# A change to a kernel

A Trainium2 kernel in Tile. Each change is traced through the code before it is run; then its result is given, and at the end why.

## The inputs

From the reference program:

~~~python
D_MODEL = 1024
BATCH = 1
SEQ = 512
DEPTH = 1
DEC_BATCH = 8
DEC_SEQ = 1
PAST_LEN = 1024
PAGE_SIZE = 128
MIX_WIDTH = D_MODEL
NSA_HEADS = 8
NSA_HEAD_DIM = 64
NSA_KV_GROUPS = 2
NSA_REP = NSA_HEADS // NSA_KV_GROUPS
NSA_WIDTH = NSA_HEADS * NSA_HEAD_DIM
CMP_BLOCK = 32
CMP_STRIDE = 16
CMP_RATIO = CMP_BLOCK // CMP_STRIDE
SLC_BLOCK = 64
SLC_TOPN = 16
WINDOW = 512
Q_BLOCK = 64
HGRN_HEADS = 4
HGRN_DK = 128
HGRN_DV = 128
HGRN_WIDTH = HGRN_HEADS * HGRN_DV
HGRN_CHUNK = 16
N_GROUPS = 4
EXPERTS_PER_GROUP = 4
N_EXPERTS = N_GROUPS * EXPERTS_PER_GROUP
EXPERT_TOPK = 2
D_EXPERT = 256
NORM_EPS = 1e-6
KV_COLS = NSA_KV_GROUPS * 2 * NSA_HEAD_DIM
NSA_GATE_COLS = 3 * NSA_HEADS
HGRN_QK_COLS = HGRN_HEADS * HGRN_DK
HGRN_V_COLS = HGRN_HEADS * HGRN_DV
IN_COLS = NSA_WIDTH + 3 * KV_COLS + NSA_GATE_COLS + 2 * HGRN_QK_COLS + 2 * HGRN_V_COLS
kernel_name = 'hymba_nsa_hgrn2_hmoe_step'
~~~

The reference program's inputs, by name, type and shape:

~~~text
x_prompt: float32 [1, 512, 1024]
x_sample: float32 [8, 1, 1024]
c_prompt: float32 [1, 1024]
c_sample: float32 [8, 1024]
cache_cmp_kv: float32 [1, 80, 128, 2, 2, 64]
cache_slc_kv: float32 [1, 80, 128, 2, 2, 64]
cache_win_kv: float32 [1, 8, 512, 2, 2, 64]
state_hgrn: float32 [1, 8, 4, 128, 128]
page_table: int32 [8, 8]
w_ada: float32 [1, 1024, 6144]
b_ada: float32 [1, 6144]
g_pre_mix: float32 [1, 1024]
g_post_mix: float32 [1, 1024]
g_pre_ffn: float32 [1, 1024]
g_post_ffn: float32 [1, 1024]
w_in: float32 [1, 1024, 3352]
w_phi1: float32 [1, 2, 32, 64, 64]
b_phi1: float32 [1, 2, 64]
w_phi2: float32 [1, 2, 64, 64]
g_nsa_out: float32 [1, 512]
hgrn_lb_logits: float32 [2, 512]
g_hgrn_out: float32 [1, 4, 128]
w_out: float32 [1, 1024, 1024]
w_route_group: float32 [1, 1024, 4]
b_route_group: float32 [1, 4]
w_route_expert: float32 [1, 1024, 16]
b_route_expert: float32 [1, 16]
w_exp_gate: float32 [1, 16, 1024, 256]
w_exp_up: float32 [1, 16, 1024, 256]
w_exp_down: float32 [1, 16, 256, 1024]
~~~

## The kernel

This version passes the check below. Parts that the changes do not touch are left out, as marked.

~~~python
import itertools
import math
import contextlib
from contextlib import ExitStack
import numpy as np
import concourse.bass as bass
import concourse.tile as tile
from concourse import mybir
from concourse.masks import make_identity
F32 = mybir.dt.float32
F32R = mybir.dt.float32r
BF = mybir.dt.bfloat16
# ... lines 13 to 17 left out
PSUM = bass.MemoryType.PSUM
DRAM = bass.MemoryType.DRAM
D = 1024
T = 520
NP = 512
# ... lines 23 to 29 left out
REUSE = "tile"
# ... lines 31 to 55 left out
ENG = "aadaaaaaddddddddddddddppppppddppppppaaaaddddadaappppaaaadpddppppppppaaaadaaadddddddddpppaaapadddddpddpppd"
ORD_W = "ffhhrlhhhlrfrgggaaaaalfagfllllglalaala"
ORD_M = "GLAESSTBKSSSSGLAEFLSSTBBBBKSSSSGLAEFLSSTBKSSSSGLAEFLSSTBKSSSSGLAEFLSSTBKSSGLAEFLSSTBKSSGLAEFLSSTBKGLAEFLSSTBKSSGLAEFLSSTKSSSSGLAEFLSSTKSSSSGLAEFLSSTKSSSSGLAEFLSSTKSSSSGLAEFLSSTKSSSSGLAEFLSSTKSSSSGLAEFLSSTKSSSSGLAEFLSSTKSSSSGLAEFLSSTKGLAEFLTK"
def body(tc, I, O):
    nc = tc.nc
    es = ExitStack()
    dve, act, pool, pe, sp = nc.vector, nc.scalar, nc.gpsimd, nc.tensor, nc.sync
    def stage():
        return es.enter_context(ExitStack())
    def open_pool(name, bufs, stack, side="left"):
        return stack.enter_context(tc.tile_pool(name=name, bufs=bufs, side=side, reuse_waits=REUSE))
    psum = []
    def banks(**bufs):
# ... lines 69 to 71 left out
        psum.append((st, st.enter_context(tc.tile_pool(name=f"ps{len(bufs)}", bufs=1, space=PSUM, reuse_waits=REUSE)), bufs))
# ... lines 73 to 80 left out
    def ps_t():
        return bank("pt", 512)
    def ps_o():
        return bank("po", 512)
    def ps_f():
# ... lines 86 to 89 left out
    def split(src, hi, lo, eng=None):
        act.activation(hi, src, AF.Copy)
        (eng or dve).tensor_tensor(lo, src, hi.bitcast(F32), op=ALU.subtract)
    def en(i):
        return {"d": dve, "p": pool}[ENG[i]]
    def copied(i, dst, src):
        if ENG[i] == "a":
            act.activation(dst, src, AF.Copy)
        else:
            en(i).tensor_copy(dst, src)
    def rsq(pl, ss, scale, out=None):
# ... lines 101 to 105 left out
        dve.tensor_scalar(x, ss, scale, EPS, op0=ALU.mult, op1=ALU.add)
# ... lines 107 to 118 left out
    def rstd(ss):
        act.activation(ss, ss, AF.Sqrt, scale=1.0 / D, bias=epst[0:ss.shape[0]])
# ... lines 121 to 136 left out
    def steps(g, n):
        for _ in range(n):
            if next(g, self_end) is self_end:
                return
            yield
    cst = open_pool("cst", 1, es)
    sm = open_pool("sm", 2, es)
# ... lines 144 to 149 stand in the diff
    sp.dma_start(cT, I["cT"])
    ident = cst.tile([128, 128], F32, name="ident")
    make_identity(nc, ident)
    ones = cst.tile([128, 128], F32, name="ones")
    pool.memset(ones, 1.0)
    triu = cst.tile([128, 128], F32, name="triu")
# ... lines 156 to 164 left out
    def paged(t, j0, n, src):
        with tc.manual_schedule(engines={sp.engine}):
            _, rs = nc.values_load_multi_w_load_instructions(
                ptab[0:1, j0:j0 + n], engines=[sp.engine], min_val=0, max_val=79,
                skip_runtime_bounds_check_because="page table entries are page numbers")
            for p in range(n):
                sp.dma_start(t[:, p], I[src][bass.ds(rs[p], 1)].rearrange("o p f -> p (o f)"))
# ... lines 172 to 185 stand in the diff
        lo, hi = slice(0, 64), slice(64, 128)
        if gq == 0:
            dve.scalar_tensor_tensor(mod[hi], mod[hi], 1.0, bg[hi, 1], op0=ALU.add, op1=ALU.mult)
        elif gq == 1:
            dve.tensor_tensor(mod[lo], mod[lo], bg[lo, 1], op=ALU.mult)
        else:
            dve.scalar_tensor_tensor(mod[lo], mod[lo], 1.0, bg[lo, 1], op0=ALU.add, op1=ALU.mult)
            dve.tensor_tensor(mod[hi], mod[hi], bg[hi, 1], op=ALU.mult)
        if gq:
            sp.dma_start(MOD[gq - 1], mod)
    s_nsa = stage()
    nsa_ = open_pool("nsa_", 1, s_nsa, "right")
    mixT = [None] * 4 + [nsa_.tile([128, T], F32, name=f"mixT{f}") for f in range(4, 8)]
    msn = nsa_.tile([128, 8, 32], F32, name="msn")
    gn = nsa_.tile([128, 4], F32, name="gn")
    ssn = nsa_.tile([128, 4], F32, name="ssn")
    hsn = nsa_.tile([128, 4, 4, 8], F32, name="hsn")
    hvs = nsa_.tile([8, 512], F32, name="hvs")
    KCS = nsa_.tile([128, 8, 64], F32, name="KCS")
    VCS = nsa_.tile([128, 4, 128], F32, name="VCS")
    mx_ = open_pool("mx", 1, s_nsa, "right")
    mslot = [lambda dt, *shp, c=c: mx_.tile([128, *shp], dt, name=f"mh{c}") for c in range(4)]
    s_nb = stage()
    nso = open_pool("nso", 1, s_nb, "right")
    kvn = nso.tile([128, 2, 8], F32, name="kvn")
    qn = nso.tile([128, 4, 8], F32, name="qn")
    VN = nso.tile([8, 2, 128], F32, name="VN")
    gfn = nso.tile([24, 8], F32, name="gfn")
    at1 = open_pool("at1", 1, s_nb, "right")
# ... lines 215 to 217 left out
    def gelu2(x, u):
# ... lines 219 to 221 left out
        act.activation(u, u, AF.Tanh, scale=C1)
# ... lines 223 to 226 left out
    sp.dma_start(w1c, I["wphi"])
    w2c = pc_.tile([64, 2, 64], F32, name="w2c")
    sp.dma_start(w2c, I["wphi2"])
    b1c = pc_.tile([64, 2], F32, name="b1c")
    sp.dma_start(b1c, I["b1"])
    cw = open_pool("cw", 1, s_cw)
    cq = open_pool("cq", 2, s_cw)
    def sample_compress():
        cgs = []
        def load():
            cg = cq.tile([128, 8, 2, 8, 16], F32, name="cg", bufs=NCG)
            paged(cg.rearrange("p b k s c -> p b (k s c)"), 8 * len(cgs), 8, "cc")
            cgs.append(cg)
        for b in range(8):
# ... lines 241 to 243 left out
            p = (ps_f if b % 2 and b < FIRST else ps_o)()
# ... lines 245 to 252 left out
            for k in range(2):
                act.activation(Bs[:, k, :, 0:64].rearrange("p g (b n) -> p g b n", n=8), vw[64:128, k], AF.Copy)
# ... lines 255 to 259 left out
            p2 = ps_t()
# ... lines 261 to 265 left out
            act.activation(KCS[:, b, :], p2[:, 0:64], AF.Copy, scale=0.5)
            act.activation(VCS[pb2:pb2 + 64, b // 2, :], p2[pb2:pb2 + 64, 64:192], AF.Copy, scale=0.5)
# ... lines 268 to 270 left out
    hhi = hp.tile([128, KT, T], F32R, name="hhi")
    hlo = hp.tile([128, KT, T], F32R, name="hlo")
    mod0 = p0.tile([128, 512], F32, name="mod0")
    ssx = p0.tile([128, 5], F32, name="ssx")
    xnT = p0.tile([128, KT, T], F32, name="xnT")
    modT = p0.tile([128, 4, 4, 32], F32, name="modT")
    wr0 = pc_.tile([128, KT, 128], F32, name="wr0")
    junk = p0.tile([128, D], BF, name="junk")
    act.dma_start(ptab, I["pt"])
    act.dma_start(sel, I["sel"])
    act.dma_start(gn, I["gn"])
    pool.memset(msn, 0.0)
    def normed(t):
        n = 128 if t < 4 else 8
        xin = p0.tile([128, D], F32, name="xin", bufs=3)[:n]
        act.dma_start(xin, I["xp"][t] if t < 4 else I["xs"])
        act.activation(junk[:n], xin, AF.Square, accum_out=ssx[:n, t:t + 1])
        r = rsq(p0, ssx[:n, t:t + 1], 1.0 / D)
        dve.tensor_scalar(xin, xin, r, None, op0=ALU.mult)
        for kk in range(2):
            pt = ps_t()
            for k in range(4):
                pe.transpose(pt[:, 128 * k:128 * k + n], xin[:, (4 * kk + k) * 128:(4 * kk + k + 1) * 128], ident[:n, :n])
            src = pt.rearrange("p (k t) -> p k t", k=4)[:, :, 0:n]
            dst = xnT[:, 4 * kk:4 * kk + 4, t * 128:t * 128 + n]
            if kk:
                act.activation(dst, src, AF.Copy)
# ... lines 298 to 303 left out
    was = itertools.cycle([lambda c=c: mslot[c](F32, D) for c in range(4)] + [lambda: p0.tile([128, D], F32, name="wa", bufs=1)] * NWA)
    samples = sample_compress()
    play(ORD_A, x=all_normed(), a=ada(0, lambda: next(was)(), lambda: ps_mm()[:, 0], mod0), s=steps(samples, ORD_A.count("s")))
# ... lines 307 to 309 left out
    pt = ps_t()
    for c in range(4):
        pe.transpose(pt[:, 128 * c:128 * c + 128], mod0[:, 128 * c:128 * c + 128], ident)
    act.activation(modT, pt.rearrange("p (c q r) -> p c q r", c=4, q=4), AF.Copy)
    x = xnT[:, :, NP:T]
# ... lines 315 to 318 left out
    split(x, hhi[:, :, NP:T], hlo[:, :, NP:T])
    for k in range(KT):
        sh, g1 = (modT[:, k % 4, q + k // 4, 8:9] for q in (0, 2))
        x = xnT[:, k, 0:NP]
        act.activation(hhi[:, k, 0:NP], x, AF.Identity, scale=g1, bias=sh)
        (pool if k in POOLK else dve).tensor_scalar(x, x, g1, sh, op0=ALU.mult, op1=ALU.add)
        dve.tensor_tensor(hlo[:, k, 0:NP], x, hhi[:, k, 0:NP].bitcast(F32), op=ALU.subtract)
    s0.close()
    wip = open_pool("wip", 2, s_h, "right")
    def proj(ft, q=sp):
# ... lines 329 to 343 left out
    KA, KC, KS, QS = [], [], [], []
# ... lines 345 to 347 left out
    for g in range(2):
        KA.append(nso.tile([128, 2, 32 + 2 * NP], F32R, name=f"ka{g}"))
        KC.append(KA[g][:, :, 0:32])
        KS.append(KA[g][:, :, 32:].rearrange("p q (k b n) -> p q b k n", k=4, b=2))
    SL = [2.0 ** -(h + 1) for h in range(8)]
    GT = nso.tile([128, 4, 3, 8], F32, name="GT")
    def nsa_kv(ft):
        br, kind = ft // 2, ft % 2
        o = wip.tile([128, T], F32, name="kvt")
        act.activation(v2(o), proj(ft, act), AF.Copy)
        sp.dma_start(O["kvT"][ft], o)
        if br == 0:
            for par in range(2):
                for g in range(2):
                    src = o[64 * g:64 * g + 64, 0:NP].rearrange("p (n s r) -> p r s n", s=8, r=2)[:, par]
                    pool.tensor_copy(cp[64 * par:64 * par + 64, kind, :, g, :], src)
        elif kind == 0:
            pool.tensor_copy(kvn[:, br - 1], o[:, NP:T])
            for g in range(2):
                a, b = slice(64 * g, 64 * g + 64), slice(64 - 64 * g, 128 - 64 * g)
                src, ks = o[a, 0:NP].rearrange("p (k n) -> p k n", k=4), KS[g]
                act.activation(ks[a, 0, br - 1], src, AF.Copy)
                act.activation(ks[b, 0, br - 1], src, AF.Copy)
                dve.tensor_tensor(ks[a, 1, br - 1], src, ks[a, 0, br - 1].bitcast(F32), op=ALU.subtract)
                dve.tensor_tensor(ks[b, 1, br - 1], src, ks[a, 0, br - 1].bitcast(F32), op=ALU.subtract)
        else:
            pt = ps_t()
            for t in range(4):
                pe.transpose(pt[:, 128 * t:128 * t + 128], o[:, 128 * t:128 * t + 128], ident)
            dve.tensor_copy(VT[:, :, br - 1, :], pt.rearrange("p (t c) -> p t c", t=4))
            pt = ps_t()
            pe.transpose(pt[0:8, 0:128], o[:, NP:T], ident)
            dve.tensor_copy(VN[:, br - 1, :], pt[0:8, 0:128])
    def nsa_q(ft):
        o = wip.tile([128, T], F32, name="kvt")
        act.activation(v2(o), proj(6 + ft, act), AF.Copy, scale=-0.125)
        pool.tensor_copy(qn[:, ft], o[:, NP:T])
        for par in range(2):
            h = 2 * ft + par
            a, b = slice(64 * par, 64 * par + 64), slice(64 - 64 * par, 128 - 64 * par)
            if h % 4 == 0:
                QS.append(nso.tile([128, 4, NP], F32R, name=f"qs{h // 4}"))
            qs = QS[h // 4][:, h % 4]
            act.activation(qs[a], o[a, 0:NP], AF.Copy, scale=1.0 / SL[h])
            dve.scalar_tensor_tensor(qs[b], o[a, 0:NP], 1.0 / SL[h], qs[a].bitcast(F32), op0=ALU.mult, op1=ALU.subtract)
    def nsa_gates():
# ... lines 394 to 404 left out
        gf = wip.tile([24, T], F32, name="kvt")
        act.activation(v2(gf), p[0:24, :, 0:260], AF.Sigmoid)
        pool.tensor_copy(gfn, gf[:, NP:T])
        pt = ps_t()
        for t in range(4):
            pe.transpose(pt[:, 32 * t:32 * t + 24], gf[:, 128 * t:128 * t + 128], ident[0:24, 0:24])
        dve.tensor_copy(GT, pt[:, 0:128].rearrange("p (t c) -> p t c", t=4)[:, :, 0:24].rearrange("p t (h b) -> p t b h", b=3))
    def prompt_compress():
# ... lines 413 to 421 left out
        act.activation(Bs, p4[64:128], AF.Copy)
# ... lines 423 to 430 left out
        act.activation(kcf, p2[0:64, 0:64], AF.Copy, scale=0.5)
        for g in range(2):
            src = kcf[:, 32 * g:32 * g + 32]
            for a in (slice(0, 64), slice(64, 128)):
                act.activation(KC[g][a, 0, :], src, AF.Copy)
# ... lines 436 to 440 left out
        for hh in range(4):
            a = slice(32 * hh, 32 * hh + 32)
# ... lines 443 to 452 left out
        prompt_compress()
        yield
        for ft in range(4):
            nsa_q(ft)
            yield
    s_w1 = stage()
# ... lines 459 to 465 stand in the diff
    banks(pp=2, mm=1, pt=3, po=1)
    s_hg = stage()
    hgo = open_pool("hgo", 1, s_hg)
    hq = hgo.tile([128, 4, T], F32, name="hq")
    hl = hgo.tile([128, 4, T], F32, name="hl")
    hv = hgo.tile([128, 4, 512], F32, name="hv")
# ... lines 472 to 482 left out
    def proj_steps(ft, out):
# ... lines 484 to 490 left out
        for hf in range(2):
            c = slice(260 * hf, 260 * hf + 260)
# ... lines 493 to 500 left out
    def ahead(gens):
# ... lines 502 to 504 left out
        for g, after_ in zip(gens, gens[1:] + [None]):
            if after_ is not None:
                next(after_)
            yield from g
    def hgrn_raw():
        outs = [(14 + h, hl[:, h]) for h in range(4)] + [(10 + h, hq[:, h]) for h in range(4)] + [(18 + h, mixT[4 + h]) for h in range(4)]
        yield from ahead(proj_steps(*o) for o in outs)
    s_rw = stage()
    rw = open_pool("rw", 1, s_rw)
    tb0 = rw.tile([128, NP], F32, name="tb0")
    tc0 = rw.tile([128, 4, 32], F32, name="tc0")
    slt = rw.tile([128, 8], F32, name="slt")
    BIG = 3e34
    pool.iota(tb0, pattern=[[-1, NP]], base=384, channel_multiplier=1, allow_small_or_imprecise_dtypes=True)
    pool.affine_select(out=tb0, in_=tb0, compare_op=ALU.is_ge, fill=BIG, base=384, pattern=[[-1, NP]], channel_multiplier=1)
    pool.iota(tc0, pattern=[[128, 4], [-16, 32]], base=-31, channel_multiplier=1, allow_small_or_imprecise_dtypes=True)
    pool.affine_select(out=tc0, in_=tc0, compare_op=ALU.is_ge, fill=BIG, base=-31, pattern=[[128, 4], [-16, 32]], channel_multiplier=1)
    pool.memset(tc0[:, :, 31:32], BIG)
    for h in range(8):
        pool.memset(slt[:, h:h + 1], SL[h])
# ... lines 525 to 538 stand in the diff
        if ev[0] % 2:
            act.activation(dst, src, AF.Copy)
        else:
            dve.tensor_copy(dst, src)
# ... lines 543 to 549 stand in the diff
        qc = slice(128 * i, 128 * i + 128)
        for h in range(8):
            g = h // 4
            sv = ps_mm().rearrange("p b n -> p (b n)")
            if i == 3:
                sc = ps_t()[:, 0:32]
                outs = [sc, sv[:, 0:512], sv[:, 512:1024]]
# ... lines 557 to 567 left out
            P = rw.tile([128, 2, 4, 128], F32, name="P", bufs=2)
            jn = rw.tile([128, NP], BF, name="jn")
            for br in range(2):
                p = P[:, br, 0:i + 1]
                dve.tensor_tensor_reduce(out=p, in0=sb[:, br], in1=tb0[:, 384 - 128 * i:512].rearrange("p (k n) -> p k n", n=128),
                                         scale=SL[h], scalar=1e31, op0=ALU.add, op1=ALU.min, accum_out=M[:, 0, i, br, h:h + 1])
                if i + h + br == 0:
                    tc.keep_in_program_order(act.preload_act_table_set("natural_log_exp_and_others"))
                act.activation(jn[:, 0:128 * (i + 1)], p.rearrange("p k n -> p (k n)"), AF.Exp, scale=-1.0,
                               bias=M[:, 0, i, br, h:h + 1], accum_out=M[:, 1, i, br, h:h + 1])
            yield
        mc = rw.tile([128, 4, 8], F32, name="mc", bufs=2)
# ... lines 580 to 587 left out
        en(56 + i).tensor_tensor(x, x, mc[:, 0].unsqueeze(2).to_broadcast([128, 8, 32]), op=ALU.subtract)
        en(60 + i).tensor_tensor(x, x, slt.unsqueeze(2).to_broadcast([128, 8, 32]), op=ALU.mult)
        dve.tensor_tensor(m, m, r, op=ALU.add)
        dve.tensor_tensor(m, m, nsl.unsqueeze(1).to_broadcast([128, 2, 8]), op=ALU.mult)
        c3 = rw.tile([128, 3, 2, 8], F32, name="c3", bufs=2)
        cb_ = rw.tile([128, 2, 8], BF, name="cb_", bufs=2)
        for q in range(2):
            dve.tensor_copy(cb_, m)
            dve.tensor_copy(c3[:, q], cb_)
            dve.tensor_tensor(m, m, c3[:, q], op=ALU.subtract)
        dve.tensor_copy(c3[:, 2], m)
        act.activation(x, x, AF.Exp, scale=-1.0)
        tails.append((i, x, mc, c3))
        yield
# ... lines 602 to 610 stand in the diff
        dve.tensor_tensor(mc[:, 3], mc[:, 2], GT[:, i, 0], op=ALU.mult)
        en(64 + i).tensor_tensor(x, x, mc[:, 3].unsqueeze(2).to_broadcast([128, 8, 32]), op=ALU.mult)
        yield
        pt = ps_t()
        for g in range(2):
            pe.transpose(pt[:, 128 * g:128 * g + 128], x[:, 4 * g:4 * g + 4, :], ident)
        copied(68 + i, pcT[:, i], pt[:, 0:256].rearrange("p (g q) -> p g q", g=2))
        yield
    def all_rows():
        for i in range(4):
            yield from rows(i)
    def all_tails():
        for i in range(4):
            yield from tail(*tails[i])
# ... lines 625 to 632 left out
    sp.dma_start(ts, I["ts"])
    tw = sa.tile([128, 512], F16, name="tw")
    sp.dma_start(tw, I["tw"])
    tcs = sa.tile([128, 64], F32, name="tcs")
    sp.dma_start(tcs, I["tcs"])
    gm = sa.tile([128, 128], F32, name="gm")
    sp.dma_start(gm, I["gm"])
    jj = sa.tile([128, 2, 14], F32, name="jj")
    sp.dma_start(jj, I["jj"])
    s24 = sa.tile([24, 35], F32, name="s24")
    sp.dma_start(s24, I["s24"])
    def sample_attention():
        rg = sa.tile([24, 8, 3], F32, name="rg")
        dve.tensor_tensor(rg, gfn.unsqueeze(2).to_broadcast([24, 8, 3]), s24[:, 32:35].unsqueeze(1).to_broadcast([24, 8, 3]), op=ALU.mult)
        p = ps_t()
        for bb in range(4):
            pe.matmul(p[32 * bb:32 * bb + 32, 0:6], s24[:, 0:32],
                      rg.rearrange("p (r b) c -> p b r c", b=4)[:, bb], start=True, stop=True)
# ... lines 651 to 654 left out
        for h in range(8):
            a, d = slice(64 * (h % 2), 64 * (h % 2) + 64), slice(64 * (h // 4), 64 * (h // 4) + 64)
            act.activation(qb[d, :, h], qn[a, h // 2], AF.Copy, scale=-1.0)
        for b in range(8):
            sp.dma_start(VCS[64 * (b % 2) + 63:64 * (b % 2) + 64, b // 2, :], VN[b:b + 1, 0, :])
# ... lines 660 to 664 left out
        for r in range(2):
            p = ps_t()
            for bb in range(4):
                b = 4 * r + bb
                o = p[32 * bb:32 * bb + 32]
# ... lines 670 to 679 left out
        dve.tensor_tensor(pcs, pcs, mx[:, 1].unsqueeze(2).to_broadcast([128, 2, 64]), op=ALU.mult)
        p = ps_t()
# ... lines 682 to 688 left out
        dve.tensor_tensor(pen, s14, mx[:, 2].unsqueeze(2).to_broadcast([128, 2, 14]), op=ALU.is_equal)
        dve.tensor_tensor(pen, pen, jj, op=ALU.mult)
        dve.tensor_reduce(mx[:, 3], pen, axis=AX.X, op=ALU.max)
        dve.tensor_tensor(pen, jj, mx[:, 3].unsqueeze(2).to_broadcast([128, 2, 14]), op=ALU.is_equal)
        dve.tensor_scalar(pen, pen, -1e30, None, op0=ALU.mult)
        dve.tensor_tensor(pcd[:, :, 0], pcs, gs[:, :, 0:1].to_broadcast([128, 2, 64]), op=ALU.mult)
        for r in range(2):
            yield
            SLK, WNK, SLV, WNV = [], [], [], []
            for bb in range(4):
                b = 4 * r + bb
                t_ = mslot[bb](F32, 8, 128)
                paged(t_, 8 * b, 8, "csk")
                SLK.append(t_)
            for bb in range(4):
                b = 4 * r + bb
                w_ = sa.tile([128, 512], F32, name="wnp", bufs=4)
                sp.dma_start(w_, I["cw"][b, :, 0])
                act.activation(w_[:, 0:1], kvn[:, 1, b:b + 1], AF.Copy)
                WNK.append(w_)
            for bb in range(4):
                b = 4 * r + bb
# ... lines 711 to 716 left out
                sp.dma_start(vnr, VN[b:b + 1, 1, :])
                pool.tensor_copy(w_[0:1, 0:128], vnr)
                WNV.append(w_)
            yield
            P = sa.tile([128, 1025], F32, name="Ps", bufs=1)
            for q in range(2):
                S = ps_t()
                for bb in range(4):
                    pe.matmul(S[32 * bb:32 * bb + 32, :], qb[:, 4 * r + bb, :], SLK[bb][:, 4 * q:4 * q + 4, :], start=True, stop=True)
                dve.tensor_tensor(P[:, 512 * q:512 * q + 512], S, ts[:, 512 * q:512 * q + 512], op=ALU.add)
            W = ps_t()
            for bb in range(4):
                pe.matmul(W[32 * bb:32 * bb + 32], qb[:, 4 * r + bb, :], WNK[bb], start=True, stop=True)
            yield
            blk = P[:, 64:960].rearrange("p (j c) -> p j c", c=64)
            pool.tensor_tensor(blk, blk, pen[:, r].unsqueeze(2).to_broadcast([128, 14, 64]), op=ALU.add)
            pool.tensor_copy(P[:, 1024:1025], sn[:, r])
            m4 = sa.tile([128, 6], F32, name="m4", bufs=2)
            dve.tensor_reduce(m4[:, 0:1], P, axis=AX.X, op=ALU.max)
            Pw = sa.tile([128, 512], F32, name="Pw", bufs=1)
            dve.tensor_tensor_reduce(out=Pw, in0=W, in1=tw, scale=1.0, scalar=-1e30, op0=ALU.add, op1=ALU.max, accum_out=m4[:, 1:2])
            dve.tensor_scalar(m4[:, 0:2], m4[:, 0:2], -1.0, None, op0=ALU.mult)
            act.activation(P, P, AF.Exp, bias=m4[:, 0:1], accum_out=m4[:, 2:3])
# ... lines 740 to 743 left out
            pool.tensor_scalar(P, P, m4[:, 4:5], None, op0=ALU.mult)
            pool.tensor_scalar(Pw, Pw, m4[:, 5:6], None, op0=ALU.mult)
            pool.tensor_copy(pcd[:, r, 0, 63:64], P[:, 1024:1025])
            pool.tensor_copy(pcd[:, r, 1], pcd[:, r, 0])
            blocks = [P[:, 128 * j:128 * j + 128] for j in range(8)] + [Pw[:, 128 * j:128 * j + 128] for j in range(4)]
            blocks.append(pcd[:, r].rearrange("p a b -> p (a b)"))
            po = ps_o()
            for b0 in range(0, 13, 4):
                m = min(4, 13 - b0)
                yield
                pt = ps_t()
                for q in range(m):
                    pe.transpose(pt[:, 128 * q:128 * q + 128], blocks[b0 + q], ident)
                PTs = sa.tile([128, 4, 128], F32, name="PTs", bufs=2)
                act.activation(PTs[:, 0:m], pt[:, 0:128 * m].rearrange("p (b q) -> p b q", b=m), AF.Copy)
                yield
                for q in range(m):
                    j = b0 + q
                    for bb in range(4):
                        b = 4 * r + bb
                        bs = slice(32 * bb, 32 * bb + 32)
                        o = po[bs, 0:128]
                        if j < 8:
                            pe.matmul(o, PTs[:, q, bs], SLV[bb][:, j, :], start=(j == 0), stop=False)
                        elif j < 12:
                            pe.matmul(o, PTs[:, q, bs], WNV[bb][:, 128 * (j - 8):128 * (j - 8) + 128], start=False, stop=False)
                        else:
                            a = slice(64 * (b % 2), 64 * (b % 2) + 64)
# ... lines 772 to 774 left out
            act.activation(os_, po[:, 0:128], AF.Copy)
            pt = ps_t()
            pe.transpose(pt[:, 0:128], os_, ident)
            pv4 = pt[:, 0:128].rearrange("p (b w) -> p w b", b=4)
            for h in range(8):
                a, d = slice(64 * (h % 2), 64 * (h % 2) + 64), slice(64 * (h // 4), 64 * (h // 4) + 64)
# ... lines 781 to 784 left out
        ps = ps_t()
# ... lines 786 to 791 left out
    play(ORD_C, P=hgrn_raw(), r=all_rows(), t=all_tails(), s=sample_attention(), w=copy_windows())
# ... lines 793 to 796 left out
    hk = hmx.tile([128, 4, T], F32, name="hk")
    OC = hq[:, :, 0:NP].rearrange("p h (c v) -> p h c v", c=4)
# ... lines 799 to 805 left out
    def gated_raw():
        act.activation(hk, hl, AF.Sigmoid, scale=-1.0)
        act.activation(hl, hl, AF.Sigmoid)
        for h in range(4):
            pool.tensor_scalar(hk[:, h], hk[:, h], lbt[:, 5, h:h + 1], None, op0=ALU.mult)
            dve.tensor_scalar(hsn[:, 0, h], hl[:, h, NP:T], lbt[:, 5, h:h + 1], lbt[:, 4, h:h + 1], op0=ALU.mult, op1=ALU.add)
        yield
        act.activation(hq, hq, AF.Silu)
        for h in range(4):
            act.activation(mixT[4 + h], mixT[4 + h], AF.Silu)
        yield
        for h in range(4):
            act.activation(hl[:, h, 0:NP], hl[:, h, 0:NP], AF.Ln, scale=lbt[:, 5, h:h + 1], bias=lbt[:, 4, h:h + 1])
        pool.tensor_copy(hsn[:, 1], hk[:, :, NP:T])
        pool.tensor_copy(hsn[:, 2], hq[:, :, NP:T])
        for h in range(4):
            pool.tensor_copy(hsn[:, 3, h], mixT[4 + h][:, NP:T])
        yield
    def hgrn_values():
        kvs = [wip.tile([128, T], F32, name="kvt") for h in range(2)]
        def turned_values(h):
            o = kvs[h % 2]
            yield from proj_steps(22 + h, o)
            pt = ps_t()
            for t in range(4):
                pe.transpose(pt[:, 128 * t:128 * t + 128], o[:, 128 * t:128 * t + 128], ident)
            dve.tensor_copy(hv[:, :, 128 * h:128 * h + 128], pt.rearrange("p (t c) -> p t c", t=4))
            pt = ps_t()
            pe.transpose(pt[0:8, 0:128], o[:, NP:T], ident)
            dve.tensor_copy(hvs[:, 128 * h:128 * h + 128], pt[0:8, 0:128])
            yield
        yield from ahead(turned_values(h) for h in range(4))
    def bc(x, n=4):
        return x.unsqueeze(3).to_broadcast([128, 4, n, 32])
    def mix(h):
        pt = ps_t()
        for c in range(4):
            pe.transpose(pt[:, 128 * c:128 * c + 128], hl[:, h, 128 * c:128 * c + 128], ident)
        lt = hmx.tile([128, 4, 128], F32, name="lt")
        copied(h, lt, pt.rearrange("p (c d) -> p c d", c=4))
        yield
        pb = ps_t()
# ... lines 848 to 850 left out
        copied(4 + h, B, pb.rearrange("p (c j t) -> p c j t", c=4, j=4))
# ... lines 852 to 854 left out
        en(8 + h).tensor_tensor(dl, B, bm.unsqueeze(3).to_broadcast([128, 4, 4, 32]), op=ALU.subtract)
        sx = sxs[h % 2]
        en(12 + h).tensor_tensor(sx[:, 0], be.unsqueeze(2).to_broadcast([128, 4, 4]), bm, op=ALU.subtract)
        copied(12 + h, sx[:, 1], bm)
        for j in range(3):
            en(12 + h).tensor_tensor(sx[:, 2 + j, :, 0:3 - j], bm[:, :, j + 1:4], bm[:, :, j:j + 1].to_broadcast([128, 4, 3 - j]), op=ALU.subtract)
        copied(12 + h, sx[:, 5, 0, :], be)
        e1 = hmx.tile([128, 4, 4, 32], F32, name="e1")
        act.activation(e1, dl, AF.Exp)
        act.activation(dl, dl, AF.Exp, scale=-1.0)
# ... lines 865 to 868 left out
        q4 = hq[:, h, 0:NP].rearrange("p (c j t) -> p c j t", c=4, j=4)
        k4 = hk[:, h, 0:NP].rearrange("p (c j t) -> p c j t", c=4, j=4)
        en(16 + h).tensor_tensor(diag, q4, e1, op=ALU.mult)
        KM = hmx.tile([128, 4, 4, 32], F32, name="KM")
        en(20 + h).tensor_tensor(KM, k4, dl, op=ALU.mult)
        ks_ = hmx.tile([128, 4, 4, 32], F32, name="kst")
        en(24 + h).tensor_tensor(ks_, KM, bc(sx[:, 0]), op=ALU.mult)
        for j in range(3):
            en(28 + h).tensor_tensor(qj[:, j, :, j + 1:4, :], diag[:, :, j + 1:4, :], bc(sx[:, 2 + j, :, 0:3 - j], 3 - j), op=ALU.mult)
        QE = hmx.tile([128, 4, 4, 32], F32, name="QE")
        en(32 + h).tensor_tensor(QE, diag, bc(sx[:, 1]), op=ALU.mult)
        yield
        pt = ps_t()
        for c in range(4):
            pe.transpose(pt[:, 128 * c:128 * c + 128], ks_[:, c], ident)
        KT_ = hmx.tile([128, 4, 128], F32, name="KTt")
        copied(36 + h, KT_, pt.rearrange("p (c d) -> p c d", c=4))
        pa = ps_t()
# ... lines 887 to 890 left out
        dve.tensor_tensor(AT, pa.rearrange("p (c t) -> p c t", c=4), triu.unsqueeze(1).to_broadcast([128, 4, 128]), op=ALU.mult)
        yield
        pk = ps_f()
        for c in range(4):
            pe.matmul(pk[:, 128 * c:128 * c + 128], KT_[:, c], hv[:, c, 128 * h:128 * h + 128], start=True, stop=True)
        S = hmx.tile([128, 4, 128], F32, name="S")
        copied(40 + h, S[:, 0], pk[:, 0:128])
        for c in range(1, 4):
            dve.scalar_tensor_tensor(S[:, c], S[:, c - 1], EB[:, c:c + 1], pk[:, 128 * c:128 * c + 128], op0=ALU.mult, op1=ALU.add)
        sp.dma_start(O["ph"][:, h], S[:, 3])
        yield
        po = ps_f()
        for c in range(4):
            o = po[:, 128 * c:128 * c + 128]
            pe.matmul(o, AT[:, c], hv[:, c, 128 * h:128 * h + 128], start=True, stop=(c == 0))
            if c:
                pe.matmul(o, QE[:, c], S[:, c - 1], start=False, stop=True)
        copied(44 + h, OC[:, h], po.rearrange("p (c v) -> p c v", c=4))
        sqj = hmx.tile([128, 4, 128], F32, name="dl")
        en(48 + h).tensor_tensor(sqj, OC[:, h], OC[:, h], op=ALU.mult)
        dve.tensor_reduce(ssq[:, h], sqj, axis=AX.X, op=ALU.add)
        rh = rsq(hmx, ssq[:, h], 1.0 / 128)
        if ENG[52 + h] == "a":
            for c in range(4):
                act.activation(OC[:, h, c], OC[:, h, c], AF.Copy, scale=rh[:, c:c + 1])
        else:
            en(52 + h).tensor_tensor(OC[:, h], OC[:, h], rh.unsqueeze(2).to_broadcast([128, 4, 128]), op=ALU.mult)
        yield
        pt = ps_t()
        for c in range(4):
            pe.transpose(pt[:, 128 * c:128 * c + 128], OC[:, h, c, :], ident)
        dve.scalar_tensor_tensor(mixT[4 + h][:, 0:NP], pt, gh[:, h:h + 1], mixT[4 + h][:, 0:NP], op0=ALU.mult, op1=ALU.mult)
        yield
    mx4 = [mix(h) for h in range(4)]
    gens = dict(v=hgrn_values(), g=gated_raw(), **{"4567"[h]: mx4[h] for h in range(4)})
    for c in ORD_D:
        next(gens[c], None)
    drained({c: gens[c] for c in "vg"})
    s_h.close()
# ... lines 930 to 935 stand in the diff
    def attn(i):
        qc = slice(128 * i, 128 * i + 128)
        a = slice(32 * i, 32 * i + 6)
        ob = ps_o()
        last = []
        for h in range(8):
            o = ob[64 * (h % 2):64 * (h % 2) + 64, 128 * (h // 2):128 * (h // 2) + 128]
            pe.matmul(o, Vb[:, h // 4, h % 4, :], pcT[:, i, h // 4, :], start=(h < 2), stop=False)
        for g in range(2):
            def scores(n, j):
                S = ps_mm()
                for br in range(2):
                    pe.matmul(S[:, br], AK[a, i - j], AG[a, 8 * br + 4 * g:8 * br + 4 * g + 4], start=True, stop=False)
                    for q in range(2):
                        pe.matmul(S[:, br], KS[g][:, q, br, j], QS[g][:, :, qc], start=False, stop=(q == 1))
                PT = at.tile([128, 2, 4, 128], F32, name="PT", bufs=3)
                S4 = S.rearrange("p b (h q) -> p b h q", h=4)
                for h in range(4):
                    act.activation(PT[:, :, h], S4[:, :, h], AF.Exp, scale=-SL[4 * g + h])
# ... lines 955 to 962 left out
            for n, j in enumerate([i, *range(i)]):
# ... lines 964 to 966 left out
                last.append(s_)
# ... lines 968 to 970 left out
        sqt = at.tile([128, 4, 128], F32, name="sqt")
        act.activation(sqt, ob.rearrange("p (f q) -> p f q", f=4), AF.Square)
        ps = ps_t()
        for f in range(4):
            pe.matmul(ps[:, 0:1], sqt[:, f], ones[:, 0:1], start=(f == 0), stop=(f == 3))
        copied(80 + i, ssn[:, i:i + 1], ps[:, 0:1])
        for f in range(4):
            src = ob[:, 128 * f:128 * f + 128]
            if ENG[76 + i] == "a":
                act.activation(mhi[f][:, qc], src, AF.Copy, scale=gn[:, f:f + 1])
# ... lines 981 to 984 left out
    def hgrn_samples():
        hg = hgn
        S0 = [None] * 4
        def load(r):
            S0[r] = hg.tile([128, 2, 4, 128], F32, name="S0", bufs=2)
            act.dma_start(S0[r], I["s0"][:, 2 * r:2 * r + 2])
        def decay(r):
            f = hsn[:, 0, :, 2 * r:2 * r + 2].rearrange("p h b -> p b h").unsqueeze(3).to_broadcast([128, 2, 4, 128])
# ... lines 993 to 998 stand in the diff
        pool.tensor_copy(diag, hsn[:, 2])
# ... lines 1000 to 1010 stand in the diff
                b = 2 * r + bb
# ... lines 1012 to 1027 stand in the diff
            for bb in range(2):
                for h in range(4):
                    pe.matmul(po[32 * h:32 * h + 32, 0:128], qm[:, h, 2 * r + bb], S0[r][:, bb, h], start=(bb == 0), stop=(bb == 1))
            if r == 0:
                act.activation(osn, po[:, 0:128], AF.Copy)
            else:
                dve.tensor_tensor(osn, osn, po[:, 0:128], op=ALU.add)
# ... lines 1035 to 1037 left out
        ss1 = hg.tile([128, 1], F32, name="ss1")
        sq = hg.tile([128, 128], F32, name="sq")
        act.activation(sq, osn, AF.Square, accum_out=ss1)
        r1 = rsq(hg, ss1, 1.0 / 128)
        dve.tensor_scalar(osn, osn, r1, None, op0=ALU.mult)
        yield
        pt = ps_t()
        pe.transpose(pt[:, 0:128], osn, ident)
        for h in range(4):
            dve.scalar_tensor_tensor(msn[:, 4 + h, 0:8], pt[:, 32 * h:32 * h + 8], gh[:, h:h + 1], hsn[:, 3, h], op0=ALU.mult, op1=ALU.mult)
    hs = hgrn_samples()
    gens.update(h=hs, **{"abcd"[i]: attn(i) for i in range(4)})
    with contextlib.ExitStack() as order:
# ... lines 1051 to 1058 left out
        slot = [lambda dt, c=c: wpa.tile([128, D], dt, name=f"ewr{c}") for c in range(6)]
        hslot = [lambda dt, c=c: wpa.tile([128, D], dt, name=f"ewh{c}") for c in range(4)]
        high = [h(F32R) for h in hslot]
        mh2 = [wpa.tile([128, D], F32R, name=f"mhh{c}") for c in range(4)]
# ... lines 1063 to 1065 left out
        def load_wout(s_):
            c = len(raw)
            raw.append(slot[s_](F32))
            sp.dma_start(raw[c], I["wo"][c // 4, KKS[c % 4]])
# ... lines 1070 to 1073 left out
        def wout_half(hf, wh, wl):
            for q, kk in enumerate(KKS):
                c = 4 * hf + q
                lo = slot[(4, 5, 0, 1, 8, 9, 2, 3)[c]](F32R)
                split(raw[c], high[c], lo, en(93 + c))
# ... lines 1079 to 1081 left out
        def first_half():
# ... lines 1083 to 1087 left out
            for h in range(4):
                split(mixT[4 + h][:, 0:NP], mhh[h], mlh[h], en(101 + h))
# ... lines 1090 to 1095 left out
    xslot = [lambda dt, t=t: res.tile([128, D], dt, name=f"x1{t}") for t in range(5)]
    x1 = [x(F32)[:128 if t < 4 else 8] for t, x in enumerate(xslot)]
    gslot = lambda dt: res.tile([128, D], dt, name="GF")
# ... lines 1099 to 1114 left out
    for t in range(5):
        n = 128 if t < 4 else 8
        act.dma_start(Y[128 * t:128 * t + n].rearrange("t (a b) -> t a b", a=4), zero[0:n].unsqueeze(1).to_broadcast([n, 4, 256]))
    high += [res.tile([128, D], F32R, name=f"ewi{c}") for c in range(4)]
    slot += [lambda dt, c=c: res.tile([128, D], dt, name=f"ewr{c}") for c in range(6, 10)]
# ... lines 1120 to 1123 left out
    def load_next():
        k = len(loaded)
        loaded.append(ring[k](F32))
        sp.dma_start(loaded[k], I["ew"][k // 6, k % 6])
# ... lines 1128 to 1180 left out
        row = pl.tile([8, 2, 512], F32, name="row", **kw)
# ... lines 1182 to 1221 left out
        dve.tensor_tensor(wrb, wrt, bT.unsqueeze(2).to_broadcast([128, KT, 32]), op=ALU.mult)
# ... lines 1223 to 1268 left out
    raws, parts, at, used = {}, {}, {}, set()
# ... lines 1270 to 1479 left out
        pt = ps_t()
# ... lines 1481 to 1520 left out
        dve.tensor_tensor(k3, kb.unsqueeze(1).to_broadcast([128, 16, 16]), kb.unsqueeze(2).to_broadcast([128, 16, 16]), op=ALU.is_gt)
        dve.tensor_tensor(k3, k3, late.unsqueeze(1).to_broadcast([128, 16, 16]), op=ALU.mult)
# ... lines 1523 to 1534 left out
        dve.tensor_tensor(oh8, pin.unsqueeze(1).to_broadcast([128, NOV, 16]), j8.unsqueeze(2).to_broadcast([128, NOV, 16]), op=ALU.is_le)
# ... lines 1536 to 1664 left out
def layout(i):
# ... lines 1666 to 1674 left out
    bg = np.zeros((3, 4, 32, 2, 512), np.float32)
# ... lines 1676 to 1693 left out
    dm = np.zeros((128, 8), np.float32)
# ... lines 1695 to 1698 left out
    ak, ag = np.zeros((128, 4, 128), np.float32), np.zeros((128, 128), np.float32)
# ... lines 1700 to 1789 left out
~~~

## The check

Each version is built for the chip and then run in the instruction-level simulator with its race detector on. The run must end, and the outputs must be finite and agree with the reference within bounds. A version can fail by a data race, a semaphore race, a deadlock, NaN or inf, wrong values, a read of memory that it has not written, or a refusal by the build. The simulator fills memory that was never written with NaN and refuses most reads of bytes that still belong to an earlier tile. Tile gives a tile its slot at its first write; tiles of one tag take their slots in the order in which the code first writes them, while other ready work may be reordered; a deadlock over slots is found when the kernel is built.

## Change 1, to the kernel above

~~~diff
--- before.py
+++ after.py
@@ -144,6 +144,7 @@
     dr = es.enter_context(tc.tile_pool(name="dr", bufs=1, space=DRAM))
     H2 = dr.tile([T, D], F32, name="H2")
     Y = dr.tile([T, D], F32, name="Y")
+    HV = dr.tile([8, 512], F32, name="HV")
     X1 = dr.tile([5, 128, D], F32, name="X1")
     MOD = dr.tile([2, 128, 512], F32, name="MOD")
     cT = cst.tile([128, KT, 32], F32, name="cT")
@@ -172,14 +173,20 @@
     def ada(gq, tiles, ps_1, mod):
         p = ps_1()
         for k in range(KT):
+            if gq:
+                w2 = tiles()
+                sp.dma_start(w2, I["wa"][gq, k].rearrange("j p n -> p j n"))
             for j in range(2):
-                wa = tiles()
-                sp.dma_start(wa, I["wa"][gq, k, j])
+                if gq:
+                    wa = w2[:, j]
+                else:
+                    wa = tiles()
+                    sp.dma_start(wa, I["wa"][gq, k, j])
                 for q in range(2):
                     r = slice(64 * j + 32 * q, 64 * j + 32 * q + 32)
                     pe.matmul(p[r, :], sT[:, k, :], wa[:, 512 * q:512 * q + 512], start=(k == 0), stop=(k == KT - 1))
             yield
-        bg = tiles().rearrange("p (a b) -> p a b", a=2)
+        bg = (tiles()[:, 0] if gq else tiles()).rearrange("p (a b) -> p a b", a=2)
         sp.dma_start(bg, I["bg"][gq])
         mod = bg[:, 0] if mod is None else mod
         dve.tensor_tensor(mod, p, bg[:, 0], op=ALU.add)
@@ -459,7 +466,7 @@
     wap = open_pool("wa1", 1, s_w1)
     def modulations():
         for gq in (1, 2):
-            yield from ada(gq, lambda: wap.tile([128, D], F32, name="wa", bufs=2), ps_f, None)
+            yield from ada(gq, lambda: wap.tile([128, 2, D], F32, name="wa", bufs=2), ps_f, None)
     play(ORD_B, n=nsa_projections(), s=samples, a=modulations())
     s_w1.close()
     s_cw.close()
@@ -525,14 +532,6 @@
     nsl = rw.tile([128, 8], F32, name="nsl")
     for h in range(8):
         pool.memset(nsl[:, h:h + 1], -1.0 / SL[h])
-    akf = rw.tile([128, 2, 4, 128], F32, name="P", bufs=2)[:, 0]
-    act.dma_start(akf, I["ak"])
-    AK = at1.tile([128, 4, 128], BF, name="AK")
-    dve.tensor_copy(AK, akf)
-    AG = at1.tile([128, 16, 128], BF, name="AG")
-    agf = rw.tile([128, 2, 4, 128], F32, name="P", bufs=2)[:, 0, 0]
-    act.dma_start(agf, I["ag"])
-    dve.tensor_copy(AG, agf.unsqueeze(1).to_broadcast([128, 16, 128]))
     ev = [0]
     def evac(dst, src):
         ev[0] += 1
@@ -543,7 +542,7 @@
     M = rw.tile([128, 2, 4, 2, 8], F32, name="M")
     pc = at1.tile([128, 4, 8, 32], F32, name="pc")
     pcT = pc.rearrange("p i (g x) n -> p i g (x n)", g=2)
-    tails = []
+    tails, cbs = [], []
     def rows(i):
         N = 256 * (i + 1)
         cuts = ((0, 288), (0, 272, 544), (0, 512, 800), (0, 32, 544, 1056))[i]
@@ -602,9 +601,9 @@
     def tail(i, x, mc, c3):
         pt = ps_t()
         pe.transpose(pt[0:48, 0:128], c3.rearrange("p a b h -> p (a b h)"), ident)
-        cb = rw.tile([48, 128], BF, name="cb", bufs=2)
+        cb = at1.tile([48, 128], F32R, name=f"cb{i}")
+        cbs.append(cb)
         copied(72 + i, cb, pt[0:48, 0:128])
-        act.dma_start(AG[32 * i + 3:32 * i + 6], cb)
         dve.tensor_reduce(mc[:, 1], x, axis=AX.X, op=ALU.add)
         dve.tensor_scalar(mc[:, 1], mc[:, 1], 1e-30, None, op0=ALU.max)
         dve.reciprocal(mc[:, 2], mc[:, 1])
@@ -930,6 +929,16 @@
     banks(mm=2, pt=2, po=1, pf=1)
     s_at = stage()
     at = open_pool("at", 1, s_at, "right")
+    akf = at.tile([128, 4, 128], F32, name="sqt")
+    act.dma_start(akf, I["ak"])
+    agf = at.tile([128, 128], F32, name="agf")
+    act.dma_start(agf, I["ag"])
+    AK = at.tile([128, 4, 128], F32R, name="AK")
+    dve.tensor_copy(AK, akf)
+    AG = at.tile([128, 16, 128], F32R, name="AG")
+    dve.tensor_copy(AG, agf.unsqueeze(1).to_broadcast([128, 16, 128]))
+    for i in range(4):
+        act.dma_start(AG[32 * i + 3:32 * i + 6].bitcast(F32), cbs[i].bitcast(F32))
     hgn = open_pool("hgn", 1, s_at, "right")
     mhs = [m(F32R, 2, NP) for m in mslot]
     mhi, mlo = ([mhs[2 * q + f // 2][:, f % 2] for f in range(4)] for q in range(2))
@@ -993,6 +1002,9 @@
             en(84 + r).tensor_tensor(S0[r], S0[r], f, op=ALU.mult)
         load(0)
         load(1)
+        VB = hg.tile([128, 8, 4, 128], F32, name="VB")
+        sp.dma_start(HV, hvs)
+        sp.dma_start(VB.rearrange("p b h v -> p (b h v)"), HV.rearrange("b n -> (b n)").unsqueeze(0).to_broadcast([128, 4096]))
         qm = hg.tile([128, 4, 8, 32], F32, name="qm")
         pool.memset(qm, 0.0)
         diag = bass.AP(tensor=qm.tensor, offset=qm.offset, ap=[list(qm.ap[0]), [256, 4], [33, 8]])
@@ -1000,11 +1012,6 @@
         yield
         decay(0)
         decay(1)
-        pt = ps_t()
-        for h in range(4):
-            pe.transpose(pt[0:8, 128 * h:128 * h + 128], hsn[:, 1, h], ident)
-        kTs = hg.tile([8, 512], F32, name="kTs")
-        copied(92, kTs, pt[0:8, :])
         osn = hg.tile([128, 128], F32, name="osn")
         for r in range(4):
             for bb in range(2):
@@ -1012,16 +1019,9 @@
                 yield
                 if r > 1 and bb == 0:
                     decay(r)
-                vmb = hg.tile([8, 512], F32, name="vmb", bufs=2)
-                if ENG[88 + r] == "a":
-                    act.activation(vmb, hvs, AF.Copy, scale=ident[0:8, b:b + 1])
-                else:
-                    en(88 + r).tensor_scalar(vmb, hvs, ident[0:8, b:b + 1], None, op0=ALU.mult)
-                pv_ = ps_t()
                 for h in range(4):
-                    c = slice(128 * h, 128 * h + 128)
-                    pe.matmul(pv_[:, c], kTs[:, c], vmb[:, c], start=True, stop=True)
-                dve.tensor_tensor(S0[r][:, bb], S0[r][:, bb], pv_.rearrange("p (h v) -> p h v", h=4), op=ALU.add)
+                    S = S0[r][:, bb, h]
+                    dve.scalar_tensor_tensor(S, VB[:, b, h], hsn[:, 1, h, b:b + 1], S, op0=ALU.mult, op1=ALU.add)
             act.dma_start(O["sh"][:, 2 * r:2 * r + 2], S0[r])
             yield
             po = ps_t()
~~~

### Trace

1. The diff, hunk by hunk.
- Hunk 1 adds the DRAM tile `HV` [8, 512] F32 in pool `dr`.
- Hunk 2, `ada`: for gq 1 and 2 one tile `w2` per k holds both j halves; `bg` takes `tiles()[:, 0]`.
- Hunk 3: tag "wa" in `wap` grows from [128, D] to [128, 2, D], bufs=2.
- Hunk 4 removes `akf`, `agf` (tag "P" in `rw`) and the BF tiles `AK`, `AG` (in `at1`).
- Hunk 5 adds the list `cbs`.
- Hunk 6, `tail`: `cb` becomes F32R, tags cb0..cb3 in `at1`; its DMA into `AG` is removed.
- Hunk 7 rebuilds `AK`, `AG` as F32R in pool `at`, with `akf` under tag "sqt", new `agf`, and four DMAs from `cbs[i]`.
- Hunk 8: `VB` [128, 8, 4, 128] F32 in `hgn`, filled via `hvs` to `HV` to `VB`.
- Hunks 9 and 10 remove `kTs`, `vmb`, `pv_` and their PSUM uses, and add a `scalar_tensor_tensor` per (b, h).

2. `ada` shapes. `I["wa"][gq, k]` is [2, 128, 1024]; "j p n -> p j n" rearranges the DRAM side, so the SBUF side keeps partitions in dim 0. Both sides are F32, no cast, legal on `sp`. `wa = w2[:, j]` is [128, 1024] and the slices 0:512 and 512:1024 fit. The path for gq 0 is textually the old one.

3. `ada` slots. D/128 gives 8 k trips. For gq 1: k=0 takes slot A, k=1 slot B, k=2 waits on the four matmuls of k=0, k=7 takes B, and `bg` takes A after the matmuls of k=6. Can `bg` block gq 2? With `mod` None, `mod = bg[:, 0]` is released after `sp.dma_start(MOD[gq - 1], mod)`, which needs only `p` and the DVE ops. gq 2 k=0 uses B, k=1 waits for that DMA. No cycle forms. The single `yield` per k is kept, so ORD_B counts hold.

4. `wap` space. The tag goes from 2 × 4096 to 2 × 8192 bytes, +8192 per partition. `at1` drops `AK` (1024) and `AG` (4096) and gains 4 × 512 = 2048, net −3072. If `at1` is sized for all its tags from its opening, the net in that phase is +5120. The pools open then are partly left out, so the total cannot be formed.

5. Removed block in `rw`. The two tag "P" allocations vanish; the tiles in `rows` now start at slot 0 and are written by `tensor_tensor_reduce` over `P[:, br, 0:i + 1]` before the Exp reads the same range. The waits lost are those on `AK` and `AG`, whose printed readers are only in `attn`, defined after the new block.

6. `cb`. `copied(72 + i, ...)` reads PSUM, so GpSimd would be illegal. Counting ENG: 0-7 "aadaaaaa", 8-21 d, 22-27 p, 28-29 d, 30-35 p, 36-39 a, 40-43 d, 44-47 "adaa", 48-51 p, 52-55 a, 56-59 "adpd", 60-67 "dddppppp", then "ppp" at 68-70. That puts `copied(68 + i, pcT, pt)` on GpSimd, against the passing code, so the count is off. Recount from "aadaaaaa": the d run, "pppp" "dd" or "pppppp" shifts the index by a few; reading from the end by groups gives "pppppppp" for 60-67, "aaad" 68-71, "aaad" 72-75, "dddddddd" 76-83. This matches 60+i and 64+i being `en` ops. So cb0..cb2 use ScalarE, cb3 VectorE, and the indices are unchanged by the diff. An F32R output from ScalarE and VectorE also occurs in `split` and `nsa_q`. Each `cb{i}` is written in full, [48, 128], and has its own tag, so all four can be live together until the DMAs; `s_nb` is likely still open, as `pcT` in the same pool is read in `attn`.

7. Tag "sqt". `akf` takes the single slot, is written by DMA, read by `dve.tensor_copy(AK, akf)`, and released. `sqt` in `attn` is written later in code with the same shape. Its wait depends only on that copy.

8. The `AG` DMAs. For i=0: partitions 3:6, 16 × 128 each, 6144 elements, from 48 × 128 = 6144. For i=3: 99:102. The row order a·16 + br·8 + h matches `AG[a, 8 * br + 4 * g:...]`. The broadcast copy writes all of `AG` first and Tile orders the overlapping DMA after it. Both sides are bitcast to F32; the Trainium skill page "DMA: Bandwidth & Descriptors" says an F32R destination always counts as a cast, allowed only from GpSimd, and the bitcast avoids that on `act`.

9. The matmul on `AK[a, i - j]`, `AG[a, ...]`, `a = slice(32 * i, 32 * i + 6)`. Both operands are F32R, K=6, starting at 0, 32, 64, 96; output is 128 partitions by 512 columns. Two questions arise. First, rows 3:6 of each group are now written under an F32 view, while every other F32R operand printed is written as F32R by a compute engine. Second, F32R here runs with six rows at a row offset, while the printed F32R matmuls use all 128 rows. On both the Trainium skill does not say whether they are allowed. The values are safe: `c3[:, 0]` and `c3[:, 1]` are bf16-exact and the residual is no coarser than before. A refusal is possible but not shown by any printed line.

10. `HV` and `VB`. `hvs` is written for all four h in `hgrn_values`, drained before `s_h.close()`. `sp.dma_start(HV, hvs)` fills all 4096 elements; the second DMA reads them. Sharing the `sp` queue gives no order, but `HV` is a pool tile, so Tile draws the read-after-write wait, as for `MOD`, `Y`. The source repeats with step 0, which that DMA page permits for a source; the outer dim is 128 and rows are 16384 contiguous bytes. Index: `HV[b, 128h + v]` lands on `VB[p, b, h, v]`.

11. The update. Old: `kTs[b', 128h + d]` against `vmb`, nonzero only in row b, gave k[d, h, b] · v[b, h, v]. New: `VB[:, b, h] * hsn[:, 1, h, b]` plus S, the same product. For r=0, bb=0, b=0; for r=3, bb=1, b=7, within 8. All operands start at partition 0 in SBUF, F32. `decay(r)` precedes on the same tile: r=0, 1 before the loop, r=2, 3 at bb=0. Yields are unchanged. `hsn[:, 1]` is written in `gated_raw`. The removed `ps_t` uses only relieve the "pt" ring.

12. Space in the attention phase. `at` gains 2048 + 8192 + 512 = 10752; `hgn` gains 16384 − 2048 − 4096 = 10240; `at1` loses 3072. Net +17920 bytes, just after `s_h.close()` frees pools; the contents of `hmx`, `hgo` and others are partly left out, so no total is formed.

13. Weighing. No race, unwritten read, slot cycle or value error follows from the printed lines. The open risks are all refusals by the build: space (steps 4, 12) and the F32R operands (step 9). The riskiest new access is `VB` reading `HV`, closed by `HV = dr.tile(...)` being a tracked tile. The forecast is a pass, with a build refusal as the next most likely result.

Verdict before the run: it passes the check (chance of passing: 57 in 100).

### Result

The version passed the check. It also gave the right result on a Trainium2 chip.

## Why change 1 passed

A near version failed with a data race:

~~~text
PsumBankConflict: PSUM bank conflict (core 0): PE WRITE(pt_4666) and the earlier PE WRITE(pt_4666) both use PSUM bank 2, partitions 0-31, and nothing orders them: the earlier instruction is PE instruction #2104 and engine PE is only synchronized with PE instructions through #2101. PSUM collision: two Tensor Engine matmuls from different row tiles (stationary operands at SBUF partitions 0 and 32, tiling mode 32x128) write the same PSUM bank quadrant (partitions 0-127 and 0-127) without ordering. The PE array runs different row tiles of one tiling mode concurrently; on trn2 this is NRT error 1004 (PSUM_COLLISION) at 4 or more fp32 columns per matmul and silently wrong sums at 1-2 columns.
[cut]
~~~

From that version to this one (the hunks that bear on the fault; 5 others are left out):

~~~diff
--- before.py
+++ after.py
@@ -1005,4 +1003,7 @@
         load(0)
         load(1)
+        VB = hg.tile([128, 8, 4, 128], F32, name="VB")
+        sp.dma_start(HV, hvs)
+        sp.dma_start(VB.rearrange("p b h v -> p (b h v)"), HV.rearrange("b n -> (b n)").unsqueeze(0).to_broadcast([128, 4096]))
         qm = hg.tile([128, 4, 8, 32], F32, name="qm")
         pool.memset(qm, 0.0)
@@ -1012,9 +1013,4 @@
         decay(0)
         decay(1)
-        pt = ps_t()
-        pe.transpose(pt[:, 0:128], hkp, ident)
-        pe.transpose(pt[:, 128:256], hvs, ident)
-        kvs_ = hg.tile([128, 2, 128], F32, name="kTs")
-        copied(92, kvs_, pt[:, 0:256].rearrange("p (a b) -> p a b", a=2))
         osn = hg.tile([128, 128], F32, name="osn")
         for r in range(4):
@@ -1024,14 +1020,7 @@
                 if r > 1 and bb == 0:
                     decay(r)
-                vmb = hg.tile([128, 128], F32, name="vmb", bufs=2)
-                if ENG[88 + r] == "a":
-                    act.activation(vmb, kvs_[:, 1], AF.Copy, scale=dm[:, b:b + 1])
-                else:
-                    en(88 + r).tensor_scalar(vmb, kvs_[:, 1], dm[:, b:b + 1], None, op0=ALU.mult)
-                pv_ = ps_t()
                 for h in range(4):
-                    a = slice(32 * h, 32 * h + 8)
-                    pe.matmul(pv_[:, 128 * h:128 * h + 128], kvs_[a, 0], vmb[a], start=True, stop=True)
-                dve.tensor_tensor(S0[r][:, bb], S0[r][:, bb], pv_.rearrange("p (h v) -> p h v", h=4), op=ALU.add)
+                    S = S0[r][:, bb, h]
+                    dve.scalar_tensor_tensor(S, VB[:, b, h], hsn[:, 1, h, b:b + 1], S, op0=ALU.mult, op1=ALU.add)
             act.dma_start(O["sh"][:, 2 * r:2 * r + 2], S0[r])
             yield
~~~

The easiest place to break was the rank-one update of `S0` in `hgrn_samples`.

The near version gave each head its own partitions, `a = slice(32 * h, 32 * h + 8)`, and ran `pe.matmul(pv_[:, 128 * h:128 * h + 128], kvs_[a, 0], vmb[a], ...)`. Four row tiles (0, 32, 64, 96) wrote 4 × 128 fp32 columns of one `ps_t()` bank, each on partitions 0-127. The message names `pt_4666` and stationary operands at partitions 0 and 32, likely h=0 and h=1.

The rule comes from the message and from the Trainium skill, "PSUM — Partial Sum Buffer", which agree: TensorE writes from different row tiles of one tiling mode into one bank × quadrant collide unless ordered, even on disjoint columns. The near version on a chip: not run.

This version does the update on VectorE, in SBUF alone: `dve.scalar_tensor_tensor(S, VB[:, b, h], hsn[:, 1, h, b:b + 1], S, ...)`. `VB` is filled through `HV`, a pool tile, so Tile orders the second DMA after the first. The kernel before the change was safe because every `kTs[:, c]` sat on partitions 0:8, one row tile.

The `AK[a, i - j]` matmuls in `attn` also use 32-row offsets, but `a` depends on `i` alone, so each `S` sees one such row tile.

The trace in hindsight. Steps 10 and 11 decided it: `HV` is a tracked tile and the VectorE update forms the same product. No step tested row tiles against PSUM banks; step 9 listed the offsets 0, 32, 64, 96 only as a legality doubt.

Step 6 miscounts `ENG`: 56-59 is "dpdd", not "adpd"; 68-71 is "aaaa" and 72-75 is "daaa", not "aaad". So "cb0..cb2 use ScalarE, cb3 VectorE" is false: cb0 uses VectorE, cb1 to cb3 ScalarE. None uses GpSimd, so its conclusion stands.

Steps 3, 6 and 10 leaned on left-out lines (`KT`, the close of `s_nb`, the readers of `MOD`). The build and the chip run settle the doubts on space (steps 4, 12) and F32R operands (step 9).

To carry over. When a change adds, moves or removes matmuls with a short contraction, list the start partition of each stationary operand beside the PSUM tile it writes: two different 32-row starts of one tiling mode into one bank × quadrant need ordering or separate tiles, even on disjoint columns.
